# A change to a kernel

A Trainium2 kernel in raw Bass. Each change is traced through the code before it is run; then its result is given, and at the end why.

## The inputs

From the reference program:

~~~python
D_MODEL = 1024
BATCH = 1
SEQ = 512
DEPTH = 2
N_A_LAYERS = DEPTH // 2
N_B_LAYERS = DEPTH - N_A_LAYERS
CONV_KERNEL = 31
HEAD_DIM = 64
N_HEADS = D_MODEL // HEAD_DIM
DILATED_GROUPS = ((128, 1), (512, 4), (2048, 16))
N_DGROUPS = len(DILATED_GROUPS)
GROUP_WIDTH = N_HEADS * HEAD_DIM
BLOCK = 128
ROPE_THETA = 10000.0
N_EXPERT_GROUPS = 4
EXPERTS_PER_GROUP = 4
N_EXPERTS = N_EXPERT_GROUPS * EXPERTS_PER_GROUP
TOP_K_INNER = 2
D_EXPERT = D_MODEL // 2
EPS = 1e-6
kernel_name = "yoco_conformer_dilated_attn_hmoe"
_drawn_inputs = setup_inputs
def setup_inputs(seed: int = 0) -> dict:
    key = jax.random.key(seed)
    ks = jax.random.split(key, 24)
    f32 = jnp.float32
    D = D_MODEL
    def nrm(k, shape, fan_in):
        return jax.random.normal(k, shape, f32) * (fan_in ** -0.5)
    def gain(k, shape):
        return 1.0 + 0.05 * jax.random.normal(k, shape, f32)
    def bias(k, shape):
        return 0.02 * jax.random.normal(k, shape, f32)
    return {
        "x": jax.random.normal(ks[0], (BATCH, SEQ, D), f32),
        "a_norm": gain(ks[1], (N_A_LAYERS, D)),
        "a_w_in": nrm(ks[2], (N_A_LAYERS, D, 2 * D), D),
        "a_b_in": bias(ks[3], (N_A_LAYERS, 2 * D)),
        "a_w_dw": nrm(ks[4], (N_A_LAYERS, CONV_KERNEL, D), CONV_KERNEL),
        "a_b_dw": bias(ks[5], (N_A_LAYERS, D)),
        "a_ln_g": gain(ks[6], (N_A_LAYERS, D)),
        "a_ln_b": bias(ks[7], (N_A_LAYERS, D)),
        "a_w_out": nrm(ks[8], (N_A_LAYERS, D, D), D),
        "a_b_out": bias(ks[9], (N_A_LAYERS, D)),
        "kv_norm": gain(ks[10], (D,)),
        "w_kv": nrm(ks[11], (D, 2 * N_DGROUPS * GROUP_WIDTH), D),
        "b_norm": gain(ks[12], (N_B_LAYERS, D)),
        "b_w_q": nrm(ks[13], (N_B_LAYERS, D, N_DGROUPS * GROUP_WIDTH), D),
        "b_w_o": nrm(ks[14], (N_B_LAYERS, GROUP_WIDTH, D), GROUP_WIDTH),
        "ffn_norm": gain(ks[15], (DEPTH, D)),
        "router_group": nrm(ks[16], (DEPTH, D, N_EXPERT_GROUPS), D),
        "router_expert": nrm(ks[17], (DEPTH, N_EXPERT_GROUPS, D, EXPERTS_PER_GROUP), D),
        "w_gate": nrm(ks[18], (DEPTH, N_EXPERTS, D, D_EXPERT), D),
        "w_up": nrm(ks[19], (DEPTH, N_EXPERTS, D, D_EXPERT), D),
        "w_down": nrm(ks[20], (DEPTH, N_EXPERTS, D_EXPERT, D), D_EXPERT),
        "final_norm": gain(ks[21], (D,)),
    }
def setup_inputs(seed=0):
    import zlib
    import numpy as np
    out = dict(_drawn_inputs(seed))
    spreads = {}
    factors = {'kv_norm': 3.571, 'b_norm': 8.0}
    for name, (base, spread) in spreads.items():
        noise = np.random.default_rng([zlib.crc32(name.encode()), seed]).standard_normal(out[name].shape)
        drawn = base * np.exp(spread * noise) if base else spread * noise
        out[name] = __import__('jax').numpy.asarray(drawn.astype(out[name].dtype))
    for name, factor in factors.items():
        out[name] = (out[name] * factor).astype(out[name].dtype)
    return out
~~~

## The kernel

This version passes the check below. Parts that the changes do not touch are left out, as marked.

~~~python
from contextlib import ExitStack
import concourse.bass as bass
from concourse import mybir
ALU = mybir.AluOpType
ACT = mybir.ActivationFunctionType
AX = mybir.AxisListType.X
F32 = mybir.dt.float32
F32R = mybir.dt.float32r
BF16 = mybir.dt.bfloat16
U16 = mybir.dt.uint16
U32 = mybir.dt.uint32
I32 = mybir.dt.int32
P = 128
D = 1024
T = 512
NT = T // P
KT = D // P
CONV = 31
PAD = CONV - 1
HEAD = 64
NP_HEADS = D // HEAD // 2
NG = 3
E = 16
EG = 4
F = 512
FT = F // P
EPS = 1e-6
MAXC = T // P
XB = 8
# ... lines 30 to 38 left out
BY_BANDS = (1, 3, 5, 6, 7)
KV_ORDER = ([(1, 0), (0, 0), (1, 1), (1, 2), (0, 1)] + [(1, kt) for kt in range(3, KT)]
            + [(0, kt) for kt in range(2, KT)])
V_NORM = {"a": 0, "kv": 8, "q": 16, "f0": 24, "f1": 32}
NORM_COLS = 40
ROW_BANKS = ((5, 6), (7, 1))
# ... lines 45 to 49 left out
        self.eng, self.sem, self.n, self.base = eng, sem, 0, 0
# ... lines 51 to 53 left out
    def wait(self, back=0):
        self.eng.wait_ge(self.sem, self.base + self.n - back)
# ... lines 56 to 59 left out
        self.base = i * per + 0
# ... lines 61 to 63 left out
        self.base = 0
        self.n = self.saved + self.per * trips
class Count:
    def __init__(self, sem, keys, per):
        self.sem = sem
        self.before = {k: sum(per[:i]) for i, k in enumerate(keys)}
    def at(self, key, n):
        return self.before[key] + n
class Later:
# ... lines 73 to 79 stand in the diff
    y_dram = [nc.dram_tensor(f"y_dram{l}", (2 * T, D), F32).ap() for l in range(2)]
    u_dram = nc.dram_tensor("u_dram", (KT, P, T), F32).ap()
    c_dram = nc.dram_tensor("c_dram", (KT, P, T), F32).ap()
    x_dram = nc.dram_tensor("x_dram", (T, D), F32).ap()
    with ExitStack() as ctx:
# ... lines 85 to 88 left out
        base = (nc.sbuf_base + 63) // 64 * 64
        def at(name, kib, shape, dt=F32):
            return nc.alloc_sbuf_tensor_at(name, shape, dt, offset=base + int(kib * 1024))
# ... lines 92 to 94 left out
        WR = at("WR", 48, [P, 6 * 4096])
        WO = at("WO", 144, [P, KT, D])
        SC = at("SC", 176, [P, 7680])
        ident = at("ident_sb", 206, [P, P])
# ... lines 99 to 106 left out
        wgh, wuh = at("wgh", 16, [P, KT, F], F32R), at("wuh", 144, [P, KT, F], F32R)
        wgl = [at(f"wgl{b}", 48 + 16 * b, [P, KT, F], F32R) for b in range(2)]
        wul = [at(f"wul{b}", 80 + 16 * b, [P, KT, F], F32R) for b in range(2)]
        xgh = [at(f"xgh{b}", 160 + 4 * b, [P, KT, P], F32R) for b in range(2)]
        xgl = [at(f"xgl{b}", 168 + 4 * b, [P, KT, P], F32R) for b in range(2)]
# ... lines 112 to 131 left out
        PS = [ctx.enter_context(nc.psum_tensor(f"PS{b}", [P, 512], F32)) for b in range(8)]
# ... lines 133 to 183 left out
        wg = [cut(WR, b * 4096, KT, F) for b in range(2)]
        wu = [cut(WR, (2 + b) * 4096, KT, F) for b in range(2)]
        wd = [cut(WR, (4 + b) * 4096, FT, D) for b in range(2)]
        xg = [cut(SC, b * D, D) for b in range(2)]
        gain_row = cut(SC, 6144, D)
        sil = cut(SC, 4096, F)
        hid = cut(SC, 4608, F)
        hidT = cut(SC, 5120, FT, P)
        yst = [cut(SC, 5632 + b * D, D) for b in range(2)]
# ... lines 193 to 198 stand in the diff
            nonlocal o
            n = 1
            for d in dims:
                n *= d
            ap = cut(HTQf, o, *dims)
            o += n
            return ap.bitcast(dt) if dt != F32 else ap
# ... lines 206 to 230 left out
        rk = rs(2 * NT)
        ge = rs(2 * NT, MAXC + 1)
# ... lines 233 to 246 stand in the diff
        two_i = rs(2, dt=I32)
        parity = rs(4)
        slot_ids = rs(SLOTS, dt=U32)
# ... lines 250 to 259 left out
        spread_w = [rs(T) for _ in range(2)]
# ... lines 261 to 295 left out
        half = KT // 2
# ... lines 297 to 310 left out
        x_upd = Count(sem("x_upd"), norms, [0, 0, NT, 0, NT])
        v_steps, p_steps = sem("v_steps"), sem("p_steps")
        win_in = [sem(f"win_in{b}") for b in range(2)]
        u_mm, sig_done, glu_done, conv_mm, yph_done = (sem(s) for s in ("u_mm", "sig_done", "glu_done", "conv_mm", "yph_done"))
        lead_done = Count(sem("lead_done"), ("w_in", "w_out"), [KT, KT])
        wil_done, taps_done = sem("wil_done"), sem("taps_done")
# ... lines 317 to 319 left out
        bout_added, mean_mm, ln_d, ln_sq, var_mm = (sem(s) for s in ("bout_added", "mean_mm", "ln_d", "ln_sq", "var_mm"))
        ln_n, silu_done, wout_mm = (sem(s) for s in ("ln_n", "silu_done", "wout_mm"))
        silu_lead, silu_trail = sem("silu_lead"), sem("silu_trail")
# ... lines 323 to 341 left out
        wg_in = [[sem(f"wg_in{l}{b}") for b in range(2)] for l in L2]
        wu_in = [[sem(f"wu_in{l}{b}") for b in range(2)] for l in L2]
        wd_in = [[sem(f"wd_in{l}{b}") for b in range(2)] for l in L2]
        gate_mm = [sem(f"gate_mm{l}") for l in L2]
        up_mm = [sem(f"up_mm{l}") for l in L2]
        hT_mm = [sem(f"hT_mm{l}") for l in L2]
        down_mm = [sem(f"down_mm{l}") for l in L2]
        sil_done = [sem(f"sil_done{l}") for l in L2]
        hid_done = [sem(f"hid_done{l}") for l in L2]
        hidT_done = [sem(f"hidT_done{l}") for l in L2]
        y_done = [sem(f"y_done{l}") for l in L2]
        gh_done, gl_done, uh_done, ul_done, xh_done, xl_done, y_free = (
            [sem(f"{name}{l}") for l in L2] for name in ("gh_done", "gl_done", "uh_done", "ul_done", "xh_done", "xl_done", "y_free"))
        y_stored = [[sem(f"y_stored{l}{b}") for b in range(2)] for l in L2]
# ... lines 356 to 359 left out
        rope_ab_done, hi_done, oTh_done, oTl_done, x_spilled = (sem(s) for s in ("rope_ab_done", "hi_done", "oTh_done", "oTl_done", "x_spilled"))
        rope_done, v_done = (sem(s) for s in ("rope_done", "v_done"))
        s1_mm, max_done, row_mm, vT_done, v_mm = (sem(s) for s in ("s1_mm", "max_done", "row_mm", "vT_done", "v_mm"))
        s2_mm, exp_done, pv_mm, oT_done, wo_mm = (sem(s) for s in ("s2_mm", "exp_done", "pv_mm", "oT_done", "wo_mm"))
        fin_in, y_ready, out_stored = sem("fin_in"), sem("y_ready"), sem("out_stored")
        sum_mm = [Later(u_mm, KT), Later(conv_mm, len(BY_BANDS))]
# ... lines 366 to 371 stand in the diff
        def turned(ap):
            return ap.rearrange("p (s t) -> p s t", s=PH)
        HALVES = (slice(0, TP // 2), slice(TP // 2, TP))
        block = ctx.enter_context(nc.Block())
        @block.sync
        def _(sp):
            for n in range(NT):
                sp.dma_start(X[:, n, :], x[0, n * P:(n + 1) * P, :]).then_inc(x_in[n], 16)
            for b in range(2):
                sp.dma_start(w_in_sb[b].rearrange("p a b c -> p (a b c)"), a["w_in"][b]).then_inc(win_in[b], 16)
            def expert_load(l, j, b, dst, name, s):
                src = a[name][bass.ds(j, 1), :, :].rearrange("e p n -> (e p) n") if not isinstance(j, int) else a[name][j]
                sp.dma_start(dst[b].rearrange("p a b -> p (a b)"), src).then_inc(s[l][b], 16)
# ... lines 385 to 433 left out
            def moe_sp(l):
# ... lines 435 to 454 left out
                if l == 1:
                    expert_load(1, E + 1, 1, wd, "w_down", wd_in)
                sp.wait_ge(routed.sem, routed.at(l, 1))
# ... lines 458 to 474 stand in the diff
                for b in range(2):
                    sp.wait_ge(y_stored[l][b], last * 16)
                sp.wait_ge(y_cleared.sem, y_cleared.at(32 * (l + 1)))
                for n in range(NT):
                    if n == 2:
                        sp.wait_ge(gate_mm[l], 2 * last + two + 1)
# ... lines 481 to 484 left out
            sp.wait_ge(up_mm[0], 2 * last_0 + 1)
# ... lines 486 to 490 left out
                sp.wait_ge(x_upd.sem, x_upd.at("kv", n + 1))
                sp.dma_start(x_dram[n * P:(n + 1) * P, :], X[:, n, :]).then_inc(x_spilled, 16)
            sp.dma_start(rope_t[:, :, :], a["rope"]).then_inc(att_const, 16)
            sp.wait_ge(xT_ready.sem, xT_ready.at("kv", KT))
# ... lines 495 to 522 left out
        def _(pool):
# ... lines 524 to 541 left out
            def moe_pool(l):
# ... lines 543 to 554 left out
                for b in range(2):
                    nc.gpsimd.memset(xg[b], 0.0).then_inc(iota_done.sem, 1)
                nc.gpsimd.memset(zeros, 0.0).then_inc(iota_done.sem, 1)
                pool.wait_ge(iota_done.sem, iota_done.at(l, 5))
                def gather(b, n):
                    if not isinstance(n, int) or n > 0:
                        nc.gpsimd.tensor_copy(scol[b], src_ids[:, bass.ds(2 * n + b, 1)]).then_inc(scol_done[l], 1)
                        pool.wait_ge(xgT_mm[l][b], n)
                        pool.wait_ge(scol_done[l], 2 * n + (b - 1))
                    if b > 0 or not isinstance(n, int) or n > 0:
                        nc.gpsimd.tensor_tensor(idle[:, :], ident[:, 0:1], ident[:, 0:1], ALU.mult)
                    pool.indirect_dma_start(xg[b], None, xn_dram[l], bass.IndirectOffsetOnAxis(ap=scol[b], axis=0),
                                            bounds_check=T - 1, oob_is_err=False).then_inc(gathered[l][b], 16)
                def scatter(b, n):
                    nc.gpsimd.tensor_copy(dcol[b], slot_ids[:, bass.ds(2 * n + b, 1)]).then_inc(dcol_done[l], 1)
                    pool.wait_ge(y_done[l], 2 * n + (b + 2))
                    pool.wait_ge(dcol_done[l], 2 * n + (b + 1))
                    nc.gpsimd.tensor_tensor(idle[:, :], ident[:, 0:1], ident[:, 0:1], ALU.mult)
                    pool.indirect_dma_start(y_dram[l], bass.IndirectOffsetOnAxis(ap=dcol[b], axis=0), yst[b], None,
                                            bounds_check=2 * T - 1, oob_is_err=False).then_inc(y_stored[l][b], 16)
# ... lines 575 to 578 left out
                last = pool.value_load(last_i[0:1, 0:1], min_val=E // 2 - 1, max_val=(E + XB) // 2 - 1)
                before = pool.value_load(last_i[0:1, 1:2], min_val=E // 2 - 2, max_val=(E + XB) // 2 - 2)
                def clear(b):
                    nc.gpsimd.tensor_copy(zcol[b], slot_ids[:, bass.ds(2 * last + b, 1)]).then_inc(p_steps, 1)
                    steps.n += 1
                    steps.wait()
                    nc.gpsimd.tensor_tensor(idle[:, :], ident[:, 0:1], ident[:, 0:1], ALU.mult)
                    pool.indirect_dma_start(y_dram[l], bass.IndirectOffsetOnAxis(ap=zcol[b], axis=0), zeros, None,
                                            bounds_check=2 * T - 1, oob_is_err=False).then_inc(y_cleared.sem, 16)
                def stored(n):
                    for b in range(2):
# ... lines 590 to 607 stand in the diff
                pair(before, False)
                stored(last)
            moe_pool(0)
            pool.wait_ge(xn_ready.sem, xn_ready.at("kv", NT))
# ... lines 612 to 618 left out
            def turning_sums(i):
                for t in range(6):
                    dst, g = (Qh, t) if t < 3 else (Kh, t - 3)
# ... lines 622 to 636 left out
        def _(act):
# ... lines 638 to 757 left out
            def moe_act(l):
                rows_norm_act(l)
# ... lines 760 to 837 stand in the diff
                if used is not None:
                    act.wait_ge(unit_mm, used)
                nc.scalar.activation(wh[:, s, :], wraw[:, s, :], ACT.Copy).then_inc(wh_done, 1)
# ... lines 841 to 898 left out
        def _(dve):
# ... lines 900 to 939 left out
                dve.wait_ge(lead_done.sem, lead_done.at("w_in", c + 1))
# ... lines 941 to 1087 left out
            def add_stored(n, l):
                dve.wait_ge(x_in[n], 48 * (l + 1))
                steps.step(V.scalar_tensor_tensor(X[:, n, :], yq[n][0], wt[0][:, n, :], X[:, n, :], ALU.mult, ALU.add))
                V.scalar_tensor_tensor(X[:, n, :], yq[n][1], wt[1][:, n, :], X[:, n, :], ALU.mult, ALU.add).then_inc(y_added.sem, 1)
            def add_sum(n, h):
                cols = slice(h * 512, (h + 1) * 512)
                return V.tensor_tensor(X[:, n, cols], X[:, n, cols], PS[SUM_BANKS[(2 * n + h) % 4]][:, :], ALU.add)
# ... lines 1095 to 1101 left out
                dve.wait_ge(x_upd.sem, x_upd.at(("kv", "out")[l], n + 1))
# ... lines 1103 to 1225 left out
            def moe_dve(l):
                routing(l)
                def trail(raw, hi, lo, lead_done, done, m, qs=range(2)):
                    for q in qs:
                        kts = slice(q * KT // 2, (q + 1) * KT // 2)
                        dve.wait_ge(lead_done, 2 * m + (q + 1))
# ... lines 1232 to 1243 stand in the diff
                mixing_weights(l)
# ... lines 1245 to 1252 stand in the diff
                        return ap.rearrange("p (n o) -> p n o", o=1).to_broadcast([P, NT, P])
                    to = spread_w[b].rearrange("p (n r) -> p n r", n=NT)
                    steps.step(V.scalar_tensor_tensor(mix[b], col, last2[:, b:b + 1], wt_all, ALU.is_equal, ALU.mult))
                    steps.mark(V.tensor_tensor(to, rk_hot[:, 0:NT, :], over_rows(mix[b][:, 0:NT]), ALU.mult))
                    steps.step(V.tensor_tensor(part, rk_hot[:, NT:, :], over_rows(mix[b][:, NT:]), ALU.mult))
                    if b == 0:
# ... lines 1259 to 1307 stand in the diff
            rows_norm_dve(0, wout_mm)
            two_0 = moe_dve(0)
            def trailing(s, m):
                dve.wait_ge(wh_done, m)
                V.tensor_tensor(wl[:, s, :], wraw[:, s, :], wh[:, s, :].bitcast(F32), ALU.subtract).then_inc(wl_done, 1)
# ... lines 1313 to 1315 left out
            def pair_dve(i):
                for t in range(6):
                    tab = 2 if t < 3 else 0
                    src = PS[t % 2]
# ... lines 1320 to 1387 left out
        def _(pe):
# ... lines 1389 to 1555 left out
            def moe_pe(l):
# ... lines 1557 to 1568 left out
                keep_busy(l, "rows")
# ... lines 1570 to 1582 stand in the diff
                            pe.wait_ge(ready, 2 * m + (kt // (KT // 2) + 1))
                        M.matmul(dst, xgh[b][:, kt, :], hi[:, kt, :], start=kt == 0, stop=False)
# ... lines 1585 to 1668 stand in the diff
                pe.wait_ge(ht_dve.sem, ht_dve.at("kv", KV_ORDER.index((q, kt)) + 1))
            def pair_pe(i):
# ... lines 1671 to 1674 left out
                for t in range(6):
                    hi, lo, g = (HQh, HQl, t) if t < 3 else (HTh, HTl, t - 3)
                    if t == 3:
                        pe.wait_ge(ht_act.sem, ht_act.at("kv", 2 * KT))
                        pe.wait_ge(ht_dve.sem, ht_dve.at("kv", 2 * KT))
# ... lines 1680 to 1815 left out
    ident = np.eye(P, dtype=np.float32)
# ... lines 1817 to 1856 left out
    kv = f["w_kv"].reshape(P, KT, 2, NG, NP_HEADS, P)
# ... lines 1858 to 1877 left out
~~~

## The check

Each version is built for the chip and then run in the instruction-level simulator with its race detector on. The run must end, and the outputs must be finite and agree with the reference within bounds. A version can fail by a data race, a semaphore race, a deadlock, NaN or inf, wrong values, a read of memory that it has not written, or a refusal by the build. The simulator fills memory that was never written with NaN and refuses most reads of bytes that still belong to an earlier tile.

## Change 1, to the kernel above

~~~diff
--- before.py
+++ after.py
@@ -73,7 +73,7 @@
     def __init__(self, sem, base):
         self.sem, self.base = sem, base
     def at(self, n):
-        return self.base + n
+        return n + self.base
 def build_program(nc, a):
     x, out = a["x"], a["out"]
     xn_dram = [nc.dram_tensor(f"xn_dram{l}", (T, D), F32).ap() for l in range(2)]
@@ -193,6 +193,9 @@
         rt = cut(SC, 7680 - KT * (EG + E), KT, EG + E)
         yq = [[cut((SC, HTf)[n // 2], (2 * (n % 2) + k) * D, D) for k in range(2)] for n in range(NT)]
         zeros = cut(SC, 2 * D, D)
+        wdh = at("wdh", 184, [P, FT, 512], F32R)
+        wdl = [at(f"wdl{b}", 112 + 16 * b, [P, FT, D], F32R) for b in range(2)]
+        hTh = at("hTh", 196, [P, FT, P], F32R)
         SUM_BANKS = (5, 7, 0, 1)
         o = 0
         def rs(*dims, dt=F32):
@@ -233,14 +236,15 @@
         inblk = rs(2 * NT, MAXC)
         col4 = rs(2 * NT, MAXC)
         col = rs(2 * NT)
+        hTl = at("hTl", 32 + o / 256, [P, FT, P], F32R)
         hr = rs(2 * NT, E)
         big = rs16(2 * NT * MAXC * E).rearrange("p (a b c) -> p a b c", a=2 * NT, b=MAXC)
+        match = rs(XB, MAXC - 1, E)
         over = rs(MAXC - 1, E)
         pos = cs(MAXC * E // 2).bitcast(BF16).rearrange("p (a b) -> p a b", a=MAXC)
         nover = rs(1)
         gadd = rs(2 * NT)
         half4 = rs(4)
-        match = rs(XB, MAXC - 1, E)
         blk_e = rs(E + XB, dt=I32)
         blk_f = rs(XB)
         last_i = rs(2, dt=I32)
@@ -366,6 +370,10 @@
         sum_add = [Later(glu_done, KT), Later(ln_d, KT)]
         spread_set = Later(ln_n, KT + 1)
         spread_mm, spread_sb = Later(var_mm, KT), Later(sig_done, KT)
+        hTh_done = [Later(wil_done, KT), Later(v_done, 3 * NP_HEADS)]
+        dh_done = [Later(silu_trail, KT), Later(hi_done, 2 * NP_HEADS)]
+        dl_done = [Later(bout_added, NT), Later(oTl_done, KT)]
+        down_half = [Later(yph_done, len(BY_BANDS)), Later(vT_done, 3 * NP_HEADS)]
         y_added, y_cleared = Later(taps_done, len(BY_TAPS)), Later(sem("y_cleared"), 0)
         def in_phases(ap):
             return ap.rearrange("p (t s) -> p s t", s=PH)
@@ -458,17 +466,32 @@
                 last = sp.value_load(last_i[0:1, 0:1], min_val=E // 2 - 1, max_val=(E + XB) // 2 - 1)
                 two = sp.value_load(two_i[0:1, 0:1], min_val=0, max_val=1)
                 before = sp.value_load(last_i[0:1, 1:2], min_val=E // 2 - 2, max_val=(E + XB) // 2 - 2)
-                def expert_loads(i, bs, uses):
-                    for b in bs:
-                        j = sp.value_load(blk_e[0:1, bass.ds(2 * i + b, 1)], min_val=0, max_val=E - 1) + l * E
-                        for dst, name, s, used in ((wg, "w_gate", wg_in, gate_mm), (wu, "w_up", wu_in, up_mm), (wd, "w_down", wd_in, down_mm)):
-                            sp.wait_ge(used[l], uses + b)
-                            expert_load(l, j, b, dst, name, s)
-                with sp.Fori(1, last) as i:
-                    expert_loads(i, (0, 1), 2 * i - 1)
-                expert_loads(last, (0,), 2 * before + 1)
+                def expert_of(i, b):
+                    return sp.value_load(blk_e[0:1, bass.ds(2 * i + b, 1)], min_val=0, max_val=E - 1) + l * E
+                def gate_up_loads(i, b, uses):
+                    j = expert_of(i, b)
+                    sp.wait_ge(gate_mm[l], uses + b)
+                    expert_load(l, j, b, wg, "w_gate", wg_in)
+                    sp.wait_ge(up_mm[l], uses + b)
+                    expert_load(l, j, b, wu, "w_up", wu_in)
+                def down_load(i, b, uses):
+                    j = expert_of(i, b)
+                    sp.wait_ge(down_mm[l], uses + b)
+                    expert_load(l, j, b, wd, "w_down", wd_in)
+                gate_up_loads(1, 0, 1)
+                gate_up_loads(1, 1, 1)
+                down_load(1, 0, 1)
+                with sp.Fori(2, last) as i:
+                    gate_up_loads(i, 0, 2 * i - 1)
+                    down_load(i - 1, 1, 2 * i - 3)
+                    gate_up_loads(i, 1, 2 * i - 1)
+                    down_load(i, 0, 2 * i - 1)
+                gate_up_loads(last, 0, 2 * before + 1)
+                down_load(before, 1, 2 * before - 1)
+                down_load(last, 0, 2 * before + 1)
                 with sp.If(two > 0):
-                    expert_loads(last, (1,), 2 * before + 1)
+                    gate_up_loads(last, 1, 2 * before + 1)
+                    down_load(last, 1, 2 * before + 1)
                 if l == 1:
                     sp.wait_ge(gate_mm[1], 2 * last + two + 1)
                     sp.dma_start(fin_g, a["final_norm"].to_broadcast([P, D])).then_inc(fin_in, 16)
@@ -590,18 +613,16 @@
                         pool.wait_ge(y_stored[l][b], n * 16)
                     nc.gpsimd.tensor_tensor(spare[:, 7:8], ident[:, 0:1], ident[:, 0:1], ALU.mult).then_inc(y_free[l], 1)
                 def pair(i, more):
-                    if not isinstance(i, int):
-                        stored(i)
                     for b in range(2):
                         if more:
                             pool.wait_ge(gathered[l][b], (i + 2) * 16)
                             gather(b, i + 2)
                         scatter(b, i)
                 for b in range(2):
+                    clear(b)
+                for b in range(2):
                     pool.wait_ge(gathered[l][b], 16)
                     gather(b, 1)
-                for b in range(2):
-                    clear(b)
                 pair(0, True)
                 with pool.Fori(1, before) as i:
                     pair(i, True)
@@ -760,78 +781,101 @@
                 act.wait_ge(gdiff.sem, gdiff.at(l, 1))
                 nc.scalar.activation(gexp, gexp, ACT.Exp).then_inc(gexp_done.sem, 1)
                 nc.scalar.activation(pick, pick, ACT.Exp).then_inc(gexp_done.sem, 1)
-                def lead(src, dst, w_in, done, n):
+                def lead(src, dst, w_in, done, n, qs=range(2)):
                     act.wait_ge(w_in, n * 16)
-                    for q in range(2):
+                    for q in qs:
                         kts = slice(q * KT // 2, (q + 1) * KT // 2)
                         nc.scalar.activation(dst[:, kts, :], src[:, kts, :], ACT.Copy).then_inc(done, 1)
-                def gate_lead(b, n, used):
+                def gate_lead(b, n, used, qs=range(2)):
                     if used is not None:
                         act.wait_ge(gate_mm[l], used)
-                    lead(wg[b], wgh, wg_in[l][b], gh_done[l], n)
+                    lead(wg[b], wgh, wg_in[l][b], gh_done[l], n, qs)
                 def up_lead(b, n, used):
                     if used is not None:
                         act.wait_ge(up_mm[l], used)
                     lead(wu[b], wuh, wu_in[l][b], uh_done[l], n)
-                def rows_lead(b, n):
+                def rows_lead(b, n, banks=0):
                     act.wait_ge(xgT_mm[l][b], n)
                     for q in range(2):
-                        nc.scalar.activation(xgh[b][:, 4 * q:4 * q + 4, :], PS[ROW_BANKS[b][q]][:, :].rearrange("p (a b) -> p a b", a=4),
+                        nc.scalar.activation(xgh[b][:, 4 * q:4 * q + 4, :], PS[ROW_BANKS[banks][q]][:, :].rearrange("p (a b) -> p a b", a=4),
                                              ACT.Copy).then_inc(xh_done[l], 1)
                 gate_lead(0, 1, None)
                 up_lead(0, 1, None)
                 for b in range(2):
-                    rows_lead(b, 1)
+                    rows_lead(b, 1, b)
                 act.wait_ge(routed.sem, routed.at(l, 1))
                 two = act.value_load(two_i[0:1, 0:1], min_val=0, max_val=1)
                 last = act.value_load(last_i[0:1, 0:1], min_val=E // 2 - 1, max_val=(E + XB) // 2 - 1)
-                def pair(i, more):
-                    def silu_gate(b):
-                        act.wait_ge(gate_mm[l], 2 * i + (b + 1))
-                        act.wait_ge(hid_done[l], 2 * i + (b + 1))
-                        nc.scalar.activation(sil, PS[0][:, :], ACT.Silu).then_inc(sil_done[l], 1)
+                before = act.value_load(last_i[0:1, 1:2], min_val=E // 2 - 2, max_val=(E + XB) // 2 - 2)
+                def silu_gate(i, c):
+                    act.wait_ge(gate_mm[l], 2 * i + (c + 1))
+                    act.wait_ge(hid_done[l], 2 * i + (c + 1))
+                    nc.scalar.activation(sil, PS[0][:, :], ACT.Silu).then_inc(sil_done[l], 1)
+                def down_lead(h, i, b):
+                    nc.scalar.activation(wdh[:, :, :], wd[b][:, :, h * 512:(h + 1) * 512], ACT.Copy).then_inc(dh_done[l].sem, 1)
+                def split_block(i, c):
+                    p, n = (c - 1) % 2, (c + 1) % 2
+                    act.wait_ge(hT_mm[l], 2 * i + c)
+                    nc.scalar.activation(hTh[:, :, :].rearrange("p a b -> p (a b)"), PS[2][:, :], ACT.Copy).then_inc(hTh_done[l].sem, 1)
+                    act.wait_ge(wd_in[l][p], (i + 1) * 16)
+                    if isinstance(i, int) and i == 0 and c == 1:
+                        act.wait_ge(y_cleared.sem, y_cleared.at(32 * (l + 1)))
+                    down_lead(0, i, p)
+                    silu_gate(i, c)
+                    gate_lead(n, i + 2, None, [0])
+                    act.wait_ge(down_half[l].sem, down_half[l].at(2 * i + c))
+                    down_lead(1, i, p)
+                    gate_lead(n, i + 2, None, [1])
+                    if not isinstance(i, int):
+                        act.wait_ge(y_stored[l][p], i * 16)
+                    nc.scalar.activation(yst[p][:, 0:512], PS[3][:, :], ACT.Copy)
+                    rows_lead(n, i + 2)
+                    up_lead(n, i + 2, 2 * i + (c + 1))
+                    act.wait_ge(down_mm[l], 2 * i + c)
+                    nc.scalar.activation(yst[p][:, 512:1024], PS[4][:, :], ACT.Copy).then_inc(y_done[l], 1)
+                silu_gate(0, 0)
+                gate_lead(1, 1, 1)
+                up_lead(1, 1, 1)
+                for c in (1, 2):
+                    split_block(0, c)
+                with act.Fori(1, before) as i:
+                    for c in (1, 2):
+                        split_block(i, c)
+                split_block(before, 1)
+                rows_lead(1, before + 2, 1)
+                act.wait_ge(down_mm[l], 2 * before + 2)
+                act.wait_ge(y_stored[l][1], before * 16)
+                nc.scalar.activation(yst[1][:, 0:512], PS[3][:, :], ACT.Copy)
+                nc.scalar.activation(yst[1][:, 512:1024], PS[4][:, :], ACT.Copy).then_inc(y_done[l], 1)
+                def last_pair(i):
                     def store_y(b):
-                        to = yst[b] if more else yst[0]
                         act.wait_ge(down_mm[l], 2 * i + (b + 1))
-                        act.wait_ge(y_free[l], i + 1)
-                        nc.scalar.activation(to[:, 0:512], PS[3][:, :], ACT.Copy)
-                        nc.scalar.activation(to[:, 512:1024], PS[4][:, :], ACT.Copy).then_inc(y_done[l], 1)
-                    silu_gate(0)
-                    if more:
+                        act.wait_ge(y_free[l], 2)
+                        nc.scalar.activation(yst[0][:, 0:512], PS[3][:, :], ACT.Copy)
+                        nc.scalar.activation(yst[0][:, 512:1024], PS[4][:, :], ACT.Copy).then_inc(y_done[l], 1)
+                    silu_gate(i, 0)
+                    def copy_hidT(b):
+                        act.wait_ge(hT_mm[l], 2 * i + (b + 1))
+                        if b == 1:
+                            act.wait_ge(down_mm[l], 2 * i + 1)
+                        nc.scalar.activation(hidT.rearrange("p a b -> p (a b)"), PS[2][:, :], ACT.Copy).then_inc(hidT_done[l], 1)
+                    with act.If(two > 0):
                         gate_lead(1, i + 1, 2 * i + 1)
                         up_lead(1, i + 1, 2 * i + 1)
-                        silu_gate(1)
-                        gate_lead(0, i + 2, 2 * i + 2)
-                        rows_lead(0, i + 2)
-                        up_lead(0, i + 2, 2 * i + 2)
-                        store_y(0)
-                        rows_lead(1, i + 2)
+                        silu_gate(i, 1)
+                    copy_hidT(0)
+                    act.wait_ge(spread_mm.sem, spread_mm.at(l + 1))
+                    nc.scalar.activation(spread_w[0], PS[5][:, :], ACT.Copy).then_inc(spread_sb.sem, 1)
+                    store_y(0)
+                    with act.If(two > 0):
+                        copy_hidT(1)
+                        act.wait_ge(y_done[l], 2 * i + 2)
+                        nc.scalar.activation(yst[1], yst[0], ACT.Copy)
+                        nc.scalar.activation(spread_w[1], PS[5][:, :], ACT.Copy).then_inc(hidT_done[l], 1)
+                        act.wait_ge(hidT_done[l], 2 * i + 3)
+                        nc.scalar.activation(spread_w[0], PS[6][:, :], ACT.Copy)
                         store_y(1)
-                    else:
-                        def copy_hidT(b):
-                            act.wait_ge(hT_mm[l], 2 * i + (b + 1))
-                            if b == 1:
-                                act.wait_ge(down_mm[l], 2 * i + 1)
-                            nc.scalar.activation(hidT.rearrange("p a b -> p (a b)"), PS[2][:, :], ACT.Copy).then_inc(hidT_done[l], 1)
-                        with act.If(two > 0):
-                            gate_lead(1, i + 1, 2 * i + 1)
-                            up_lead(1, i + 1, 2 * i + 1)
-                            silu_gate(1)
-                        copy_hidT(0)
-                        act.wait_ge(spread_mm.sem, spread_mm.at(l + 1))
-                        nc.scalar.activation(spread_w[0], PS[5][:, :], ACT.Copy).then_inc(spread_sb.sem, 1)
-                        store_y(0)
-                        with act.If(two > 0):
-                            copy_hidT(1)
-                            act.wait_ge(y_done[l], 2 * i + 2)
-                            nc.scalar.activation(yst[1], yst[0], ACT.Copy)
-                            nc.scalar.activation(spread_w[1], PS[5][:, :], ACT.Copy).then_inc(hidT_done[l], 1)
-                            act.wait_ge(hidT_done[l], 2 * i + 3)
-                            nc.scalar.activation(spread_w[0], PS[6][:, :], ACT.Copy)
-                            store_y(1)
-                with act.Fori(0, last) as i:
-                    pair(i, True)
-                pair(last, False)
+                last_pair(last)
             moe_act(0)
             def leading(s, n, m, used):
                 act.wait_ge(wu_raw[s], n)
@@ -1232,12 +1276,12 @@
                         V.tensor_tensor(lo[:, kts, :], raw[:, kts, :], hi[:, kts, :].bitcast(F32), ALU.subtract).then_inc(done, 1)
                 def gate_trail(b, m, qs=range(2)):
                     trail(wg[b], wgh, wgl[b], gh_done[l], gl_done[l], m, qs)
-                def up_trail(b, m):
-                    trail(wu[b], wuh, wul[b], uh_done[l], ul_done[l], m)
-                def rows_trail(b, m):
+                def up_trail(b, m, qs=range(2)):
+                    trail(wu[b], wuh, wul[b], uh_done[l], ul_done[l], m, qs)
+                def rows_trail(b, m, banks=0):
                     for q in range(2):
                         dve.wait_ge(xh_done[l], 2 * m + (q + 1))
-                        ins = V.tensor_tensor(xgl[b][:, 4 * q:4 * q + 4, :], PS[ROW_BANKS[b][q]][:, :].rearrange("p (a b) -> p a b", a=4),
+                        ins = V.tensor_tensor(xgl[b][:, 4 * q:4 * q + 4, :], PS[ROW_BANKS[banks][q]][:, :].rearrange("p (a b) -> p a b", a=4),
                                               xgh[b][:, 4 * q:4 * q + 4, :].bitcast(F32), ALU.subtract)
                     ins.then_inc(xl_done[l], 1)
                 gate_trail(0, 0, [0])
@@ -1245,8 +1289,9 @@
                 rows_trail(0, 0)
                 two = dve.value_load(two_i[0:1, 0:1], min_val=0, max_val=1)
                 last = dve.value_load(last_i[0:1, 0:1], min_val=E // 2 - 1, max_val=(E + XB) // 2 - 1)
+                before = dve.value_load(last_i[0:1, 1:2], min_val=E // 2 - 2, max_val=(E + XB) // 2 - 2)
                 gate_trail(0, 0, [1])
-                rows_trail(1, 1)
+                rows_trail(1, 1, 1)
                 up_trail(0, 0)
                 def place_last(b):
                     def over_rows(ap):
@@ -1259,49 +1304,60 @@
                         steps.step(V.tensor_tensor(to, to, part, ALU.add))
                     else:
                         V.tensor_tensor(to, to, part, ALU.add).then_inc(spread_set.sem, 1)
-                def pair(i, more):
-                    def hidden(b):
-                        dve.wait_ge(sil_done[l], 2 * i + (b + 1))
-                        dve.wait_ge(up_mm[l], 2 * i + (b + 1))
-                        V.tensor_tensor(hid, PS[1][:, :], sil, ALU.mult).then_inc(hid_done[l], 1)
-                    def copy_hidT(b):
-                        dve.wait_ge(hT_mm[l], 2 * i + (b + 1))
-                        if b == 1:
-                            dve.wait_ge(down_mm[l], 2 * i + 1)
-                        V.tensor_copy(hidT.rearrange("p a b -> p (a b)"), PS[2][:, :]).then_inc(hidT_done[l], 1)
-                    if more:
+                def hidden(i, c):
+                    dve.wait_ge(sil_done[l], 2 * i + (c + 1))
+                    dve.wait_ge(up_mm[l], 2 * i + (c + 1))
+                    V.tensor_tensor(hid, PS[1][:, :], sil, ALU.mult).then_inc(hid_done[l], 1)
+                def down_trail(h, i, c):
+                    cols = slice(h * 512, (h + 1) * 512)
+                    b = (c - 1) % 2
+                    dve.wait_ge(dh_done[l].sem, dh_done[l].at(4 * i + (2 * c - 1 + h)))
+                    V.tensor_tensor(wdl[b][:, :, cols], wd[b][:, :, cols], wdh[:, :, :].bitcast(F32), ALU.subtract).then_inc(dl_done[l].sem, 1)
+                def split_block(i, c, between=None):
+                    n, m = (c + 1) % 2, 2 * i + (c + 1)
+                    dve.wait_ge(hTh_done[l].sem, hTh_done[l].at(2 * i + c))
+                    V.tensor_tensor(hTl[:, :, :].rearrange("p a b -> p (a b)"), PS[2][:, :],
+                                    hTh[:, :, :].rearrange("p a b -> p (a b)").bitcast(F32), ALU.subtract).then_inc(hidT_done[l], 1)
+                    down_trail(0, i, c)
+                    gate_trail(n, m, [0])
+                    down_trail(1, i, c)
+                    gate_trail(n, m, [1])
+                    hidden(i, c)
+                    rows_trail(n, m)
+                    up_trail(n, m, [0])
+                    if between is not None:
+                        between()
+                    up_trail(n, m, [1])
+                def copy_hidT():
+                    dve.wait_ge(hT_mm[l], 2 * before + 2)
+                    V.tensor_copy(hidT.rearrange("p a b -> p (a b)"), PS[2][:, :]).then_inc(hidT_done[l], 1)
+                gate_trail(1, 1)
+                hidden(0, 0)
+                up_trail(1, 1)
+                with dve.Fori(0, before) as i:
+                    for c in (1, 2):
+                        split_block(i, c)
+                split_block(before, 1, copy_hidT)
+                rows_trail(1, 2 * before + 3, 1)
+                def last_pair(i):
+                    steps.wait()
+                    for b in range(2):
+                        place_last(b)
+                    with dve.If(two > 0):
                         gate_trail(1, 2 * i + 1)
-                        hidden(0)
+                    hidden(i, 0)
+                    with dve.If(two > 0):
                         up_trail(1, 2 * i + 1)
-                        copy_hidT(0)
-                        gate_trail(0, 2 * i + 2)
-                        rows_trail(0, 2 * i + 2)
-                        hidden(1)
-                        copy_hidT(1)
-                        up_trail(0, 2 * i + 2)
-                        rows_trail(1, 2 * i + 3)
-                        dve.wait_ge(down_mm[l], 2 * i + 2)
-                    else:
-                        steps.wait()
-                        for b in range(2):
-                            place_last(b)
-                        with dve.If(two > 0):
-                            gate_trail(1, 2 * i + 1)
-                        hidden(0)
-                        with dve.If(two > 0):
-                            up_trail(1, 2 * i + 1)
-                            hidden(1)
+                        hidden(i, 1)
+                    for n in range(NT):
+                        add_stored(n, l)
+                    dve.wait_ge(y_added.sem, y_added.at((l + 1) * NT))
+                    with dve.If(two > 0):
                         for n in range(NT):
-                            add_stored(n, l)
-                        dve.wait_ge(y_added.sem, y_added.at((l + 1) * NT))
-                        with dve.If(two > 0):
-                            for n in range(NT):
-                                for h in range(2):
-                                    dve.wait_ge(sum_mm[l].sem, sum_mm[l].at(2 * n + h + 1))
-                                    add_sum(n, h).then_inc(sum_add[l].sem, 1)
-                with dve.Fori(0, last) as i:
-                    pair(i, True)
-                pair(last, False)
+                            for h in range(2):
+                                dve.wait_ge(sum_mm[l].sem, sum_mm[l].at(2 * n + h + 1))
+                                add_sum(n, h).then_inc(sum_add[l].sem, 1)
+                last_pair(last)
                 return two
             dve.wait_ge(bout_added, NT)
             routing_tables(0)
@@ -1570,13 +1626,14 @@
                 pe.wait_ge(routed.sem, routed.at(l, 1))
                 two = pe.value_load(two_i[0:1, 0:1], min_val=0, max_val=1)
                 last = pe.value_load(last_i[0:1, 0:1], min_val=E // 2 - 1, max_val=(E + XB) // 2 - 1)
-                def transpose_rows(b, n):
+                before = pe.value_load(last_i[0:1, 1:2], min_val=E // 2 - 2, max_val=(E + XB) // 2 - 2)
+                def transpose_rows(b, n, banks=0):
                     pe.wait_ge(gathered[l][b], n * 16)
                     for kt in range(KT):
-                        ins = M.transpose(PS[ROW_BANKS[b][kt // 4]][:, (kt % 4) * P:(kt % 4 + 1) * P], xg[b][:, kt::KT], ident[:, :])
+                        ins = M.transpose(PS[ROW_BANKS[banks][kt // 4]][:, (kt % 4) * P:(kt % 4 + 1) * P], xg[b][:, kt::KT], ident[:, :])
                     ins.then_inc(xgT_mm[l][b], 1)
                 for b in range(2):
-                    transpose_rows(b, 1)
+                    transpose_rows(b, 1, b)
                 def project(dst, b, m, hi, lo, ready):
                     for kt in range(KT):
                         if kt % (KT // 2) == 0:
@@ -1585,84 +1642,105 @@
                         M.matmul(dst, xgh[b][:, kt, :], lo[:, kt, :], start=False, stop=False)
                         ins = M.matmul(dst, xgl[b][:, kt, :], hi[:, kt, :], start=False, stop=kt == KT - 1)
                     return ins
-                def pair(i, more):
-                    def gate(b):
-                        if b == 1:
-                            pe.wait_ge(sil_done[l], 2 * i + 1)
-                        for kt in range(KT):
-                            if kt % half == 0:
-                                pe.wait_ge(xh_done[l], 4 * i + (2 * b + kt // half + 1))
-                                pe.wait_ge(gl_done[l], 4 * i + (2 * b + kt // half + 1))
-                            M.matmul(PS[0][:, :], xgh[b][:, kt, :], wgh[:, kt, :], start=kt == 0, stop=False)
-                            M.matmul(PS[0][:, :], xgh[b][:, kt, :], wgl[b][:, kt, :], start=False, stop=False)
-                        pe.wait_ge(xl_done[l], 2 * i + (b + 1))
-                        for kt in range(KT):
-                            ins = M.matmul(PS[0][:, :], xgl[b][:, kt, :], wgh[:, kt, :], start=False, stop=kt == KT - 1)
-                        ins.then_inc(gate_mm[l], 1)
-                    def up(b):
-                        if b == 0:
-                            pe.wait_ge(xl_done[l], 2 * i + 2)
-                        project(PS[1][:, :], b, 2 * i + b, wuh, wul[b], ul_done[l]).then_inc(up_mm[l], 1)
-                    def transpose_hidden(b):
-                        pe.wait_ge(hid_done[l], 2 * i + (b + 2))
+                def gate(i, c):
+                    b = c % 2
+                    if c > 0:
+                        pe.wait_ge(sil_done[l], 2 * i + c)
+                    for kt in range(KT):
+                        if kt % half == 0:
+                            pe.wait_ge(xh_done[l], 4 * i + (2 * c + kt // half + 1))
+                            pe.wait_ge(gl_done[l], 4 * i + (2 * c + kt // half + 1))
+                        M.matmul(PS[0][:, :], xgh[b][:, kt, :], wgh[:, kt, :], start=kt == 0, stop=False)
+                        M.matmul(PS[0][:, :], xgh[b][:, kt, :], wgl[b][:, kt, :], start=False, stop=False)
+                    pe.wait_ge(xl_done[l], 2 * i + (c + 1))
+                    for kt in range(KT):
+                        ins = M.matmul(PS[0][:, :], xgl[b][:, kt, :], wgh[:, kt, :], start=False, stop=kt == KT - 1)
+                    ins.then_inc(gate_mm[l], 1)
+                def up(i, c):
+                    if c == 0:
+                        pe.wait_ge(xl_done[l], 2 * i + 2)
+                    project(PS[1][:, :], c % 2, 2 * i + c, wuh, wul[c % 2], ul_done[l]).then_inc(up_mm[l], 1)
+                def transpose_hidden(i, c):
+                    pe.wait_ge(hid_done[l], 2 * i + (c + 2))
+                    for ft in range(FT):
+                        ins = M.transpose(PS[2][:, ft * P:(ft + 1) * P], hid[:, ft::FT], ident[:, :])
+                    ins.then_inc(hT_mm[l], 1)
+                def down(i, b):
+                    pe.wait_ge(wd_in[l][b], (i + 1) * 16)
+                    pe.wait_ge(hidT_done[l], 2 * i + (b + 1))
+                    pe.wait_ge(y_done[l], 2 * i + (b + 1))
+                    for h in range(2):
                         for ft in range(FT):
-                            ins = M.transpose(PS[2][:, ft * P:(ft + 1) * P], hid[:, ft::FT], ident[:, :])
-                        ins.then_inc(hT_mm[l], 1)
-                    def down(b):
-                        pe.wait_ge(wd_in[l][b], (i + 1) * 16)
-                        pe.wait_ge(hidT_done[l], 2 * i + (b + 1))
-                        pe.wait_ge(y_done[l], 2 * i + (b + 1))
+                            ins = M.matmul(PS[3 + h][:, :], hidT[:, ft, :], wd[b][:, ft, h * 512:(h + 1) * 512],
+                                           start=ft == 0, stop=ft == FT - 1)
+                    ins.then_inc(down_mm[l], 1)
+                def split_down(h, i, c):
+                    b, to = (c - 1) % 2, PS[3 + h][:, :]
+                    pe.wait_ge(dh_done[l].sem, dh_done[l].at(4 * i + (2 * c - 1 + h)))
+                    if h == 0:
+                        pe.wait_ge(hidT_done[l], 2 * i + c)
+                        pe.wait_ge(y_done[l], 2 * i + c)
+                    for ft in range(FT):
+                        M.matmul(to, hTh[:, ft, :], wdh[:, ft, :], start=ft == 0, stop=False)
+                        M.matmul(to, hTl[:, ft, :], wdh[:, ft, :], start=False, stop=False)
+                    pe.wait_ge(dl_done[l].sem, dl_done[l].at(4 * i + (2 * c - 1 + h)))
+                    for ft in range(FT):
+                        ins = M.matmul(to, hTh[:, ft, :], wdl[b][:, ft, h * 512:(h + 1) * 512], start=False, stop=ft == FT - 1)
+                    if h == 0:
+                        ins.then_inc(down_half[l].sem, 1)
+                    else:
+                        ins.then_inc(down_mm[l], 1)
+                def split_block(i, c):
+                    gate(i, c)
+                    transpose_rows((c + 1) % 2, i + 2)
+                    split_down(0, i, c)
+                    up(i, c)
+                    split_down(1, i, c)
+                    transpose_hidden(i, c)
+                gate(0, 0)
+                up(0, 0)
+                transpose_hidden(0, 0)
+                with pe.Fori(0, before) as i:
+                    for c in (1, 2):
+                        split_block(i, c)
+                split_block(before, 1)
+                transpose_rows(1, before + 2, 1)
+                down(before, 1)
+                def last_pair(i):
+                    gate(i, 0)
+                    up(i, 0)
+                    with pe.If(two > 0):
+                        gate(i, 1)
+                    transpose_hidden(i, 0)
+                    pe.wait_ge(spread_set.sem, spread_set.at(l + 1))
+                    for b in range(2):
+                        for n in range(NT):
+                            ins = M.transpose(PS[5 + b][:, n * P:(n + 1) * P], spread_w[b][:, n * P:(n + 1) * P], ident[:, :])
+                    ins.then_inc(spread_mm.sem, 1)
+                    with pe.If(two > 0):
+                        up(i, 1)
+                    down(i, 0)
+                    def sum_rows(b, n, h):
+                        return M.matmul(PS[SUM_BANKS[(2 * n + h) % 4]][:, :], spread_w[b][:, n * P:(n + 1) * P],
+                                        yst[b][:, h * 512:(h + 1) * 512], start=True, stop=True).then_inc(sum_mm[l].sem, 1)
+                    pe.wait_ge(spread_sb.sem, spread_sb.at(l + 1))
+                    with pe.If(two > 0):
+                        transpose_hidden(i, 1)
+                        down(i, 1)
+                        pe.wait_ge(hidT_done[l], 2 * i + 3)
+                        for n in range(NT):
+                            for h in range(2):
+                                if n >= 2:
+                                    pe.wait_ge(sum_add[l].sem, sum_add[l].at(2 * (n - 2) + h + 1))
+                                sum_rows(1, n, h)
+                    pe.wait_ge(y_done[l], 2 * i + two + 2)
+                    pe.wait_ge(sum_add[l].sem, 2 * NT * two + sum_add[l].at(0))
+                    for n in range(NT):
+                        if n >= 2:
+                            pe.wait_ge(x_upd.sem, x_upd.at(("kv", "out")[l], n - 1))
                         for h in range(2):
-                            for ft in range(FT):
-                                ins = M.matmul(PS[3 + h][:, :], hidT[:, ft, :], wd[b][:, ft, h * 512:(h + 1) * 512],
-                                               start=ft == 0, stop=ft == FT - 1)
-                        ins.then_inc(down_mm[l], 1)
-                    gate(0)
-                    up(0)
-                    if more:
-                        gate(1)
-                        transpose_hidden(0)
-                        transpose_rows(0, i + 2)
-                        up(1)
-                        down(0)
-                        transpose_hidden(1)
-                        transpose_rows(1, i + 2)
-                        down(1)
-                    else:
-                        with pe.If(two > 0):
-                            gate(1)
-                        transpose_hidden(0)
-                        pe.wait_ge(spread_set.sem, spread_set.at(l + 1))
-                        for b in range(2):
-                            for n in range(NT):
-                                ins = M.transpose(PS[5 + b][:, n * P:(n + 1) * P], spread_w[b][:, n * P:(n + 1) * P], ident[:, :])
-                        ins.then_inc(spread_mm.sem, 1)
-                        with pe.If(two > 0):
-                            up(1)
-                        down(0)
-                        def sum_rows(b, n, h):
-                            return M.matmul(PS[SUM_BANKS[(2 * n + h) % 4]][:, :], spread_w[b][:, n * P:(n + 1) * P],
-                                            yst[b][:, h * 512:(h + 1) * 512], start=True, stop=True).then_inc(sum_mm[l].sem, 1)
-                        pe.wait_ge(spread_sb.sem, spread_sb.at(l + 1))
-                        with pe.If(two > 0):
-                            transpose_hidden(1)
-                            down(1)
-                            pe.wait_ge(hidT_done[l], 2 * i + 3)
-                            for n in range(NT):
-                                for h in range(2):
-                                    if n >= 2:
-                                        pe.wait_ge(sum_add[l].sem, sum_add[l].at(2 * (n - 2) + h + 1))
-                                    sum_rows(1, n, h)
-                        pe.wait_ge(y_done[l], 2 * i + two + 2)
-                        pe.wait_ge(sum_add[l].sem, 2 * NT * two + sum_add[l].at(0))
-                        for n in range(NT):
-                            if n >= 2:
-                                pe.wait_ge(x_upd.sem, x_upd.at(("kv", "out")[l], n - 1))
-                            for h in range(2):
-                                sum_rows(0, n, h)
-                with pe.Fori(0, last) as i:
-                    pair(i, True)
-                pair(last, False)
+                            sum_rows(0, n, h)
+                last_pair(last)
             moe_pe(0)
             norm_pe("kv")
             def prepared(q, kt):
~~~

### Trace

1. Hunks in order.
- `Later.at`: operands swapped.
- Buffers: `wdh` at 184 KiB (8 KiB), `wdl[b]` at 112+16b, `hTh` at 196, `hTl` (2 KiB) over the routing scratch that follows `col`. `match` moves to just after `big`.
- Four reused semaphore pairs: `hTh_done`, `dh_done`, `dl_done`, `down_half`.
- SP: the down loads are separated from the gate and up loads.
- Pool: `stored(i)` leaves `pair`, and `clear` moves ahead of the second gather.
- ACT, DVE and PE: blocks become a software pipeline `split_block(i, c)`. The down product is split into high and low parts, and rows use banks 5 and 6 except for the first and last odd block. `last_pair` keeps the old tail.

2. `Later.at` gives the same sum. Space: WR covers 48..144, so `wdl[b]` lies exactly on `wd[b]` (112, 128), as `wgl` does on `wg`. SC starts at 176. `xg` fills 176..184, `zeros` 184..188, `sil` 192..194, `hid` 194..196, `hidT` 196..198 and `yst` 198..206. So `wdh` (184..192) covers `zeros` and stops at `sil`, and `hTh` equals `hidT`. `hTl` needs 512 floats; `hr` has 128, `big` 256 and `match` 384, so it ends inside `match`. These are routing scratch, and `routing(l)` and `mixing_weights(l)` stand before the splits on DVE. Their full reader list is left out.

3. Is `wdh` written while the clearing DMAs still read `zeros`? ACT does `act.wait_ge(y_cleared.sem, y_cleared.at(32 * (l + 1)))` before the first `down_lead`. Two clears of 16 per layer give 32 and then 64. Pool's clears wait on nothing that ACT makes later, so that overlap is ordered and causes no cycle.

4. Block coverage. PE gates block 0, then blocks 2i+1 and 2i+2 for i = 0..before-1, then 2·before+1, then the last pair. With last=7, before=6: gates 0, 1..12, 13, 14, and 15 under `two > 0`. Split downs cover 0..12 and `down(before, 1)` does 13. Row transposes give blocks 2..13 in the loop, 14 in `split_block(before, 1)`, then 15. Pool gathers n=0, 1, then i+2 up to before+1=7, eight per buffer, which matches `(before+2)*16`.

5. SP counts. `gate_up_loads(i,0,2i-1)` waits gate count 2i-1, so block 2i-2 is finished; b=1 waits 2i. `down_load(i-1,1,2i-3)` waits 2i-2, meaning block 2i-3 is done. At last=7 the tail waits 13 for gate, 12 for `down_load(6,1,11)`, and 13 for `down_load(7,0,13)`. Each is the previous user of that buffer.

6. Can block (0,1) deadlock? ACT: `hT_mm`≥1, `hTh`, `wdh` half 0 (dh 1), silu, half a gate lead, then down_half≥1. DVE: `hTl`, `down_trail(0)` at dh 1, giving dl 1. PE waits dh 1, hidT 1, y_done 1 and dl 1, then raises down_half. ACT makes dh 2 and DVE dl 2; `up(0,1)` needs only block 1's lows, made by `up_trail(1, 1)`. `hidden(0,1)` follows `down_trail(1)`, and PE's h=1 half does not need hidden. The trip completes. At trip (1,1) the dh waits are 5 and 6, after the four of trip 0. No cycle appears.

7. PSUM. ACT reads PS[2] before DVE, because DVE waits `hTh_done`; PE rewrites it after `hidT_done`. PS[5] and PS[6] are rewritten after `gate(i,c)` waited `xl_done` 2i+c+1, so their previous rows are consumed. PS[1] takes the last odd rows after `transpose_hidden(before,1)` waited for `hidden`, which read it. The next `up` waits `xl_done` 2·last+2. PS[3] is copied after `down_half` while PE writes PS[4], a different bank. These close.

8. Operands and reused semaphores. Does the second half of `wdh` overwrite live data? ACT waits `down_half`, whose PE group waited `dl_done`, so DVE and PE have both read the first half. For the next block, `hT_mm` follows the h=1 matmuls in PE order, and the Trainium skill's TensorE page says matmuls complete in program order. The bases KT, NT, `len(BY_BANDS)`, 3·NP_HEADS and so on rest on increments that are left out.

9. `yst`. ACT waits `y_stored[l][p]` ≥ 16i before block 2i+p, which covers scatter i-1 of that buffer. The last pair waits `y_free` ≥ 2. `stored(last)` gives one; the old counts (last+1 waited, last made by `stored`) imply one initial increment, whose line is left out. At i=0 the new copy no longer waits on that initial increment, and what it guarded is not shown.

10. Which other waits went with `stored(i)` in Pool's `pair`? It waited `y_stored[l][b]` ≥ 16i for both b before any scatter of pair i. `scatter(b, n)` begins with `nc.gpsimd.tensor_copy(dcol[b], ...)`, and only then waits y_done 2n+b+2. The indirect DMA of pair n-1 takes its offsets from the same `dcol[b]`. Is the overwrite ordered after that DMA some other way?

11. Middle trip i=3, b=0. Before the copy Pool waits `gathered[0]` ≥ 80, then in `gather(0,5)` `xgT_mm[0]` ≥ 5 and `scol_done`. `xgT_mm[0]`=5 comes from PE's `split_block(3,1)` right after `gate(3,1)`. That gate leans on ACT through `split_block(2,2)`, whose y_stored waits are at most 32: pair 1 and earlier. Scatter (0,2) would be y_stored[0] ≥ 48, first waited by ACT in `split_block(3,1)` after `down_half`, later than the transpose. Nothing orders that scatter's completion before the copy.

12. Last trip, `pair(before, False)`: the copy into `dcol[0]` follows `scatter(1, before-1)` directly, whose wait y_done 2·before+1 means ACT finished `split_block(before-1, 2)`. That again proves only the earlier scatters. For b=1 the preceding `scatter(0,i)` waits y_done 2i+2, which proves y_stored[0] ≥ 16i but says nothing about scatter (1,i-1). ACT's new y_stored wait protects `yst` and the DMA issue, not the `dcol` copy ahead of them.

13. Might Pool queue order cover it? The DMA page says the completion semaphore is the ordering a kernel author has. The Trainium skill does not say that an indirect DMA's offsets are fully read before the next Pool instruction. On the gather side every `tensor_copy` by which Pool overwrites `scol[b]` still stands behind `pool.wait_ge(gathered[l][b], ...)`, and `clear` has its own `zcol[b]`. The scatter side has lost its counterpart.

14. Tail: DVE's `copy_hidT` makes hidT 2·before+2, `down(before,1)` waits exactly that, and `last_pair` waits 2·last+1 next. Consistent.

15. Weighing. The split arithmetic, counts and banks hold as traced. The one fault found is the rewrite of `dcol[b]` against the previous scatter's read of it, unordered on every middle trip in both layers. A smaller doubt is the unguarded first `yst` write. The forecast is a data race on `dcol`, with the reservation that the race detector may treat offset reads as part of Pool's in-order work.

Verdict before the run: it fails with a data race (chance of passing: 36 in 100).

### Result

The version failed with a data race.

~~~text
RaceCondition: Single-core race (core 0)
WRITE(HTQ_51) without proper synchronization with prior op READ(HTQ_51) that updates y_stored00 to 16, but this WRITE only waited on y_stored00 >= 0.
Prior Instruction I-1162 :  PL DMACopy out=[dt.float32@y_dram0_set:[[1024, 1024], [1, 1024]]] in=[dt.float32@SC_54_set+5632:[[7680, 128], [1, 1024]], dt.uint32@HTQ_51_set+2227:[[4096, 128], [1, 1]], R[Pool_val_1023_1160]] queue=qPoolDynamic mode=Copy oob_is_err=False cce_op=AluOpType.bypass single_packet=False ant_dge_precooked=False  update:S[y_stored00]+=16
Current Instruction I-1205 :  PL TensorCopy out=[dt.uint32@HTQ_51_set+2227:[[4096, 128], [1, 1]]] in=[dt.uint32@HTQ_51_set:R[Pool_tmp_1212][[4096, 128], [1, 1]]]  update:S[dcol_done0]++1
~~~

## Trying a fix

Steps 10 to 12 found this. I-1162 is the indirect DMA of `scatter(0, n)`, raising y_stored00 to 16; I-1205 is the next `tensor_copy` into `dcol[0]`, having waited only for 0. `scatter` must wait for 16n itself; restoring `stored(i)` would upset the new `y_free` count.

~~~diff
--- before.py
+++ after.py
@@ -590,4 +590,6 @@
                                             bounds_check=T - 1, oob_is_err=False).then_inc(gathered[l][b], 16)
                 def scatter(b, n):
+                    if not isinstance(n, int):
+                        pool.wait_ge(y_stored[l][b], n * 16)
                     nc.gpsimd.tensor_copy(dcol[b], slot_ids[:, bass.ds(2 * n + b, 1)]).then_inc(dcol_done[l], 1)
                     pool.wait_ge(y_done[l], 2 * n + (b + 2))
~~~

Before each copy into `dcol[b]`, 16n on `y_stored[l][b]` means that all n earlier scatters of that buffer have landed, so their offset reads are over. Each was issued earlier by Pool, so no cycle arises, and the next increment follows the wait. `y_free` still ends at its planned count. The remaining risk is a fault that the first race hid, above all `hTl` over routing scratch or a reused semaphore's base. Chance of passing: 77 in 100.

The patched version passed the check.

The run confirms that the `dcol` race is gone and that no second fault shows; the patched version was not run on a chip. The patch cures the fault and gives up only the overlap of the copy with the same buffer's previous scatter. "Before each copy into `dcol[b]`" is too wide: n = 0 skips the wait, having no earlier scatter in its layer. The forecast's doubts about `hTl` and the semaphore bases touch left-out lines; the pass showed neither.

## Why change 1 failed

The rule that decides the case comes from the message: an indirect DMA's read of its offsets ends, for the checker, only at its completion semaphore. The DMA page agrees that this semaphore is the ordering an author has. Before the change, `stored(i)` waited for it on Pool, for both buffers, ahead of the copy that opens `scatter`. Whether a chip would be harmed is not settled here.

The trace in hindsight. The forecast before the first run was right. Steps 10 to 12 decided it, and they hold: the `gathered`, `xgT_mm` and `scol_done` waits do not stand in for the lost one. Step 11 worked i = 3 (80 for `gathered`, 5 for `xgT_mm`, at most 32 for `y_stored`); the message likely shows the same gap at i = 1, with 48, 3 and 0.

Step 8's semaphore bases and step 9's initial `y_free` increment rest on left-out lines. The first `yst` write of step 9 is unchanged in the patched version, which passed. That pass also ends step 6's deadlock question for the simulator. The failure message ends step 15's doubt whether offset reads count as Pool's in-order work: the checker does not treat them so.

To carry over. When a completion wait is moved from the issuing queue to another engine to free a data buffer, check everything else the DMA reads, its offset column included, and find the wait, direct or through another engine, that orders the rewrite of that column after the DMA's completion.
